# A change to a kernel

A Trainium2 kernel in raw Bass. Each change is traced through the code before it is run; then its result is given, and at the end why.

## The inputs

From the reference program:

~~~python
D_MODEL = 1024
BATCH = 1
SEQ = 512
DEPTH = 1
D_MIX = D_MODEL
D_A = D_MIX // 2
D_B = D_MIX - D_A
CHUNK = 128
H_A = 4
HD_A = D_A // H_A
H_B = 4
HD_B = D_B // H_B
CONV_W = 31
D_FF = 4 * D_MODEL
IN_COLS = 2 * D_A + 2 * D_B
EPS = 1e-6
HEAD_DIM = 64
DSA_HEADS = 8
DIFF_HEADS = 4
DIFF_DIM = 64
IDX_HEADS = 8
IDX_DIM = 64
TOPK_MAX = 256
D_FF_2 = 4 * D_MODEL
ROPE_THETA = 10000.0
Q_BLOCK = 128
NEG = -1e30
DSA_W = DSA_HEADS * HEAD_DIM
DIFF_W = DIFF_HEADS * 2 * DIFF_DIM
MIX_W = DSA_W + DIFF_W
IN_SIZES = (DSA_W, DSA_W, DSA_W,
            IDX_HEADS * IDX_DIM, IDX_DIM, IDX_HEADS,
            DIFF_W, DIFF_W, DIFF_W)
IN_COLS_2 = int(sum(IN_SIZES))
SPLIT_POINTS = tuple(int(v) for v in np.cumsum(IN_SIZES)[:-1])
f32 = jnp.float32
_drawn_inputs = setup_inputs
def setup_inputs(seed=0):
    out = dict(first_inputs(seed))
    for name, value in second_inputs(seed + 1).items():
        if name != "x":
            out[name + "_2"] = value
    return out
def setup_inputs(seed=0):
    import zlib
    import numpy as np
    out = dict(_drawn_inputs(seed))
    spreads = {}
    factors = {'sgu_ln_g': 9.54,
     'sgu_ln_b': 23.607,
     'conv_ln_b': 3.391,
     'g_post_mix_2': 3.989,
     'g_pre_mlp_2': 12.617,
     'g_post_mlp_2': 45.136,
     'g_diff_sub_2': 12.129,
     'lambda_q1_2': 43.528,
     'lambda_k1_2': 200.0,
     'lambda_q2_2': 2.781,
     'sgu_b': 3.059}
    for name, (base, spread) in spreads.items():
        noise = np.random.default_rng([zlib.crc32(name.encode()), seed]).standard_normal(out[name].shape)
        drawn = base * np.exp(spread * noise) if base else spread * noise
        out[name] = __import__('jax').numpy.asarray(drawn.astype(out[name].dtype))
    for name, factor in factors.items():
        out[name] = (out[name] * factor).astype(out[name].dtype)
    return out
~~~

## The kernel

This version passes the check below. Parts that the changes do not touch are left out, as marked.

~~~python
from contextlib import ExitStack
import math
import numpy as np
import concourse.bass as bass
from concourse import mybir
F32 = mybir.dt.float32
F32R = mybir.dt.float32r
ALU = mybir.AluOpType
ACT = mybir.ActivationFunctionType
P = 128
D = 1024
S = 512
KT = D // P
TB = S // P
FF = 4 * D
FT = FF // P
FH = FT // 2
TAPS = 31
PAD = TAPS - 1
HEADS = 8
HD = 64
TOPK = 128
DIFF_HEADS = 4
EPS = 1e-6
NEG = -1e30
TAKEN = -3e38
LAM_INIT = 0.8 - 0.6 * math.exp(0.0)
IDX_SCALE = (8 ** -0.5) * (64 ** -0.5)
ATT_SCALE = 64 ** -0.5
SLOTS = 4
POOL_TILES = 2
C_GLU = 0
C_V = C_GLU + 8
C_U = C_V + 4
C_OUT1 = C_U + 4
C_FF1 = C_OUT1 + 8
C_IDXK = C_FF1 + 4 * FH
C_QI = C_IDXK + 1
C_QD = C_QI + 4
C_KD = C_QD + 4
C_VD = C_KD + 4
C_VA = C_VD + 4
C_QA = C_VA + 4
C_KA = C_QA + 4
C_OUT2 = C_KA + 4
C_FF2 = C_OUT2 + 8
CHUNKS = C_FF2 + 4 * FH
E_V, E_U, E_OUT1 = 8, 12, 16
E_FF1 = E_OUT1 + 16
E_P2 = E_FF1 + 2 * FH
E_VD = E_P2 + 13
E_VA = E_VD + 4
E_QA = E_VA + 4
E_OUT2 = E_QA + 8
E_FF2 = E_OUT2 + 16
DIFF_TILES = DIFF_HEADS * TB
TILES = DIFF_TILES + HEADS * TB
FILL_FROM = 21
STEPS_AFTER = (2, 1, 2, 1, 2, 1, 1, 1)
def pieces_at(n):
    if n < FILL_FROM:
        return range(0)
    doubled = (24, 28, 32, 36)
    first = n - FILL_FROM + sum(d < n for d in doubled)
    return range(first, first + 1 + (n in doubled))
def tile_of(n):
    if n < DIFF_TILES:
        return True, n // TB, n % TB
    return False, (n - DIFF_TILES) // TB, n % TB
def score_tile(n):
    return 2 * n if n < DIFF_TILES else DIFF_TILES + n
COLS = {}
_at = 0
for _name, _n in (("norm1", 8), ("norm2", 8), ("final", 8), ("pre_mix", 8), ("post_mix", 8),
# ... lines 75 to 78 left out
NCOLS = _at
ROW_LNG, ROW_LNB, ROW_BS, ROW_LAM = 0, S, 2 * S, 3 * S
NROWS = 3 * S + 4 * HD
def build(nc, a):
    ctx = ExitStack()
    with ctx:
        place = [nc.sbuf_base + (-nc.sbuf_base) % 64]
        def size(shape):
            return 4 * int(np.prod(shape[1:]))
        def at(name, shape, dt, offset):
            return nc.alloc_sbuf_tensor_at(name, shape, dt, offset=offset)
        def sb(name, shape, dt=F32):
            offset = place[0]
            place[0] += size(shape) + (-size(shape)) % 32
            return at(name, shape, dt, offset)
        def sem(name):
            return ctx.enter_context(nc.semaphore(name))
        x = sb("x", [P, KT, S])
        xh = sb("xh", [P, KT, S], F32R)
# ... lines 98 to 113 left out
        ss = sb("ss", [P, S])
# ... lines 115 to 146 left out
        vd = at("vd", [P, TB, 512], F32, ul_at + 8192)
# ... lines 148 to 150 left out
        ym = at("ym", [P, KT, S], F32, uh_at + 8192)
# ... lines 152 to 161 left out
        kept = [tmb[0], tmb[1], rb, ss]
        assert behind + 16384 <= nc.sbuf_usable_end, (behind + 16384, nc.sbuf_usable_end)
        bank = [ctx.enter_context(nc.psum_tensor(f"bank{i}", [P, S], F32)) for i in range(8)]
        NB = bank[7]
# ... lines 166 to 169 left out
        high_ready, split_ready, chunk_done = sem("high_ready"), sem("split_ready"), sem("chunk_done")
# ... lines 171 to 174 left out
        xh_ready, xl_ready, sq_ready, sq_added = sem("xh_ready"), sem("xl_ready"), sem("sq_ready"), sem("sq_added")
        evacuated, down_out = sem("evacuated"), sem("down_out")
# ... lines 177 to 187 left out
        natural_done, even_out_done = sem("natural_done"), sem("even_out_done")
# ... lines 189 to 196 left out
        scores_done, shifted, exp_done, probs_ready, turned, pT_ready, pv_done, o_kept = (
            sem("scores_done"), sem("shifted"), sem("exp_done"), sem("probs_ready"), sem("turned"),
            sem("pT_ready"), sem("pv_done"), sem("o_kept"))
# ... lines 200 to 202 left out
        def col(name, k, n=1):
            return cols[:, COLS[name] + k:COLS[name] + k + n]
# ... lines 205 to 247 left out
            def high(c):
                nc.gpsimd.tensor_scalar(wh[c][:], raw[c][:], 1.0, 1.0, ALU.mult, ALU.mult).then_inc(high_ready, 1)
            def low(c):
                nc.gpsimd.tensor_tensor(wl[c][:], raw[c][:], wh[c][:].bitcast(F32), ALU.subtract
                                        ).then_inc(split_ready, 1)
# ... lines 253 to 260 left out
            def split_rounds(first, last):
                with pool.Fori(first, last) as i:
                    for c in range(SLOTS):
                        pool.wait_ge(raw_loaded[c], i * 16 + 16)
                        pool.wait_ge(chunk_done, i * SLOTS + (c - SLOTS + 1))
                        pool.sem_inc(slot_open, 1)
                        high(c)
                        pool.wait_ge(high_ready, i * SLOTS + (c + 1))
                        low(c)
            def split_chunk(n):
                pool.wait_ge(raw_loaded[n % SLOTS], 16 * (n // SLOTS + 1))
                pool.wait_ge(chunk_done, n - SLOTS + 1)
                high(n % SLOTS)
                pool.wait_ge(high_ready, n + 1)
                low(n % SLOTS)
            def glu(j):
                pool.wait_ge(sig_ready, j + 1)
                pool.wait_ge(glu_ready, j)
                nc.gpsimd.tensor_tensor(gpad[:, j, PAD:], gpad[:, j, PAD:], tmb[j][:], ALU.mult).then_inc(glu_ready, 1)
            def head_low(h):
                pool.wait_ge(mixb_high, h + 1)
                nc.gpsimd.tensor_tensor(ul[:, 4 + h], tmb[2 + h % 2][:], uh[:, 4 + h].bitcast(F32), ALU.subtract
                                        ).then_inc(mixb_low, 1)
            def v_shift():
                for t in range(TB):
                    pool.wait_ge(v_gained, t + 1)
                    nc.gpsimd.tensor_tensor(vg[:, t], vg[:, t], rows[:, ROW_LNB:ROW_LNB + S], ALU.add
                                            ).then_inc(v_done, 1)
# ... lines 289 to 311 left out
        def _(pe):
            mm = nc.tensor.matmul
            def three(out, wh_, wl_, mh, ml, start, stop):
                mm(out, wh_, mh, start=start, stop=False)
                mm(out, wh_, ml, start=False, stop=False)
                return mm(out, wl_, mh, start=False, stop=stop)
            def chunk_transposed(s, out, mh, ml, operand=None, tiles0=0, start=True, stop=True, halfway=None):
                for k in range(8):
                    if operand is not None:
                        pe.wait_ge(operand[0], operand[1] + k + 1)
                    ks = slice(k * P, k * P + P)
                    last = three(out, wh[s][:, ks], wl[s][:, ks], mh[:, tiles0 + k], ml[:, tiles0 + k],
                                 start and k == 0, stop and k == 7)
                    if k == 3 and halfway is not None:
                        halfway()
                last.then_inc(chunk_done, 1)
# ... lines 328 to 362 left out
            def norm_sums(i, src, which, ready, count, src2=None):
                if i >= 1:
                    pe.wait_ge(bc_used, i)
                pe.wait_ge(ready, count)
                for t in range(TB):
                    last = mm(NB[:, t:t + 1], src[:, t * P:t * P + P], inv[:, which:which + 1], start=True, stop=True)
                if src2 is not None:
                    for t in range(TB):
                        last = mm(NB[:, 4 + t:5 + t], src2[:, t * P:t * P + P], inv[:, which:which + 1],
                                  start=True, stop=True)
                last.then_inc(sums_done, 1)
            def norm_spread(i):
                pe.wait_ge(diag_ready, i + 1)
                mm(NB[:], ones[:], diag[:].rearrange("p a b -> p (a b)"), start=True, stop=True).then_inc(bc_done, 1)
            def conv_center(h):
                if h:
                    pe.wait_ge(cm_ready, h)
                pe.wait_ge(conv_step, (h + 1) * TAPS)
                mm(bank[4][:], center[:], conv_a[:, h % 2], start=True, stop=False)
                mm(bank[4][:], center[:], conv_o[:, h % 2], start=False, stop=True).then_inc(centered, 1)
            def mix_tokens(h):
                if h == 0:
                    pe.wait_ge(sguw_masked, 1)
                    pe.wait_ge(v_done, TB)
                if h >= 2:
                    pe.wait_ge(mix_used, h - 1)
                out = bank[5 + h % 2]
                for c in range(TB):
                    mm(out[:, c * P:c * P + P], vg[:, c, h * P:h * P + P], sguw[:, h], start=True, stop=False)
                    last = mm(out[:, c * P:c * P + P], ones[0:1, :], rows[0:1, ROW_BS + h * P:ROW_BS + h * P + P],
                              start=False, stop=True)
                last.then_inc(mixed, 1)
# ... lines 395 to 418 left out
            def out1(side, m, ks):
                n = C_OUT1 + 4 * side + m
                pe.wait_ge(split_ready, n + 1)
                for o in range(2):
                    out = 2 * m + o
                    b = (0, 1, 2, 3, 5, 6, 2, 3)[out] if side else out % 4
                    if ks[0] == 0 and side and m == 2:
                        pe.wait_ge(mix_used, 4)
                    elif ks[0] == 0:
                        pe.wait_ge(evacuated, E_OUT1 + (out + 5 if side else out - 3))
                    for k in ks:
                        pe.wait_ge((mixa_low, mixb_low)[side], k + 1)
                        ws = slice(k * 256 + o * P, k * 256 + o * P + P)
                        last = three(bank[b][:], wh[n % SLOTS][:, ws], wl[n % SLOTS][:, ws],
                                     uh[:, 4 * side + k], ul[:, 4 * side + k], k == 0, k == 3)
                if ks[-1] == 3:
                    last.then_inc(chunk_done, 1)
            for m in range(4):
                out1(0, m, range(4))
# ... lines 438 to 494 left out
            def project(n, u, operand=None):
                pe.wait_ge(split_ready, n + 1)
                pe.wait_ge(evacuated, E_P2 + u - 3)
                chunk_transposed(n % SLOTS, bank[u % 4][:], xh, xl, operand=operand)
            def logits(i0):
                for i in range(i0, i0 + 4):
                    tb, h = 1 + i // HEADS, i % HEADS
                    N = (tb + 1) * P
# ... lines 503 to 512 left out
                    mm(bank[4 + i % 4][:, 0:N], qi[r, h // 2, tb * P:tb * P + P], ki[r, 0:N],
                       start=True, stop=True).then_inc(logit_done, 1)
            project(C_IDXK, 0, operand=(xl_ready, 2 * KT))
            norm_sums(6, ss, 0, sq_added, 4 * KT, src2=ss2)
# ... lines 517 to 523 left out
            for t in range(TB):
                last = nc.tensor.transpose(bank[6][:, t * 32:t * 32 + 32], tmp[3][64:96, t * P:t * P + P],
                                           ident[64:96, 64:96])
            last.then_inc(wi_transposed, 1)
            project(C_QI + 3, 4)
            project(C_QD, 5)
# ... lines 530 to 535 left out
            def scores(n):
                diff, h, tb = tile_of(n)
                N = (tb + 1) * P
# ... lines 539 to 546 left out
                for g in ((2 * h, 2 * h + 1) if diff else (h,)):
# ... lines 548 to 551 left out
                    mm(bank[4 + i % 2][:, 0:N], q[r, g // 2, tb * P:tb * P + P], k[r, g // 2, 0:N],
                       start=True, stop=True).then_inc(scores_done, 1)
            def turn(n):
                diff, h, tb = tile_of(n)
                pe.wait_ge(probs_ready, n + 1)
                if n == DIFF_TILES:
                    pe.wait_ge(evacuated, E_OUT2)
                elif n:
                    pe.wait_ge(pT_ready, n if diff else n - 1)
                out = bank[3 if diff or n % 2 else 0]
                for j in range(tb + 1):
                    last = nc.tensor.transpose(out[:, j * P:j * P + P], probs[2 * (n % 3)][:, j * P:j * P + P], ident[:])
                last.then_inc(turned, 1)
            def values(n):
                diff, h, tb = tile_of(n)
                if diff:
                    out, v, cs = bank[6][:], vd, slice(h * P, h * P + P)
                    if tb == 0 and h:
                        pe.wait_ge(o_kept, h)
                else:
                    pair = h // 2
                    out = bank[(1, 6)[pair % 2]][64 * (h % 2):64 * (h % 2) + 64]
                    v, cs = va, slice(h * HD, h * HD + HD)
                    if tb == 0 and h == 2:
                        pe.wait_ge(o_kept, DIFF_HEADS)
                    elif tb == 0 and h % 2 == 0 and h:
                        pe.wait_ge(xl_ready, 3 * KT + 4 + pair - 1)
                pe.wait_ge(pT_ready, n + 1)
                for j in range(tb + 1):
                    last = mm(out[:, tb * P:tb * P + P], v[:, j, cs], pT[n % 2][:, j * P:j * P + P],
                              start=j == 0, stop=j == tb)
                last.then_inc(pv_done, 1)
            def out2_part(o, k, slot, out):
                pe.wait_ge(xl_ready, 3 * KT + (k + 4) % 8 + 1)
                ws = slice(k % 4 * 256 + o % 2 * P, k % 4 * 256 + o % 2 * P + P)
                return three(out[:], wh[slot][:, ws], wl[slot][:, ws], xh[:, k], xl[:, k], k % 4 == 0, k % 4 == 3)
            def out2_piece(piece):
                o, k = divmod(piece, 4)
                n = C_OUT2 + o // 2
                if k == 0:
# ... lines 592 to 595 left out
                    if o >= 2:
                        pe.wait_ge(evacuated, E_OUT2 + o - 1)
                last = out2_part(o, 4 + k, n % SLOTS, bank[(2, 7)[o % 2]])
                if k == 3:
                    last.then_inc(chunk_done if o % 2 else even_out_done, 1)
            def step(n):
                if n + 2 <= DIFF_TILES:
                    scores(n + 2)
                if DIFF_TILES < n + 3 < TILES:
                    scores(n + 3)
                for piece in pieces_at(n):
                    out2_piece(piece)
                if 0 <= n < TILES:
                    turn(n)
                if n >= 1:
                    values(n - 1)
                if n % 4 == 1 and 1 <= n // 4 <= DIFF_HEADS:
                    h = n // 4 - 1
                    norm_sums(8 + h, sq[h % 2], 1, head_sq, 5 + h)
                if n % 4 == 3 and 1 <= n // 4 <= DIFF_HEADS:
                    norm_spread(8 + n // 4 - 1)
            step(-2)
            step(-1)
            n = 0
            for c, steps in enumerate(STEPS_AFTER):
                pe.wait_ge(split_ready, C_QA + c + 1)
                pe.wait_ge(evacuated, E_QA + max(c - 2, 0))
                chunk_transposed((C_QA + c) % SLOTS, bank[c % 3][:], xh, xl)
                for _ in range(steps):
                    step(n)
                    n += 1
            for m in range(n, TILES + 1):
                step(m)
            def out2(m, ks):
                n = C_OUT2 + 4 + m
                pe.wait_ge(split_ready, n + 1)
                if m == 1 and ks[0] == 0:
                    pe.wait_ge(evacuated, E_OUT2 + 8)
                for o in (2 * m, 2 * m + 1):
                    if m >= 2:
                        pe.wait_ge(evacuated, E_OUT2 + 8 + o - 3)
                    for k in ks:
                        last = out2_part(o, k, n % SLOTS, bank[o % 4])
                if ks[-1] == 3:
                    last.then_inc(chunk_done, 1)
            out2(0, range(3))
            out2(1, range(3))
            out2(0, range(3, 4))
            out2(1, range(3, 4))
            out2(2, range(4))
            out2(3, range(4))
            norm_sums(12, ss, 0, sq_added, 5 * KT)
            norm_spread(12)
            feed_forward(C_FF2, E_FF2, 16, 4 * KT, 2 * FH, 13, 6 * KT, True)
            pe.wait_ge(bc_used, 14)
            pe.wait_ge(sq_added, 7 * KT - 1)
            pe.wait_ge(sq_ready, 7 * KT)
            for t in range(TB):
                ts = slice(t * P, t * P + P)
                mm(NB[:, t:t + 1], ss[:, ts], inv[:, 0:1], start=True, stop=False)
                last = mm(NB[:, t:t + 1], sq[1][:, ts], inv[:, 0:1], start=False, stop=True)
            last.then_inc(sums_done, 1)
            norm_spread(14)
        @block.scalar
        def _(act):
            A = nc.scalar.activation
            act.dma_start(cols[:], a["cols"]).then_inc(cols_loaded, 16)
            def norm_sd(i):
                act.wait_ge(sums_done, i + 1 if i < 7 else i)
                A(sd[:, 0:TB], NB[:, 0:TB], ACT.Sqrt, bias=eps[:]).then_inc(sd_ready, 1)
            def norm_rb(i, out, first=None):
                act.wait_ge(bc_done, i + 1)
                if first is not None:
                    act.wait_ge(*first)
                A(out[:], NB[:], ACT.Copy).then_inc(bc_used, 1)
            squares = [0]
            def square(src, scale=1.0):
                i = squares[0]
                if i >= 2:
                    act.wait_ge(sq_added, i - 1)
                A(sq[i % 2][:], src, ACT.Square, scale=scale).then_inc(sq_ready, 1)
                squares[0] += 1
            act.wait_ge(cols_loaded, 16)
            act.wait_ge(consts_ready, 11)
            for k in range(KT):
                act.wait_ge(x_loaded[k], 16)
                A(xh[:, k], x[:, k], ACT.Copy, scale=col("norm1", k)).then_inc(xh_ready, 1)
                square(x[:, k])
            act.dma_start(sguw[:], a["sguw"]).then_inc(sguw_loaded, 16)
# ... lines 685 to 687 left out
            def sigmoid(j):
                act.wait_ge(evacuated, 2 * j + 2)
                A(tmb[j][:], tmp[j][:], ACT.Sigmoid).then_inc(sig_ready, 1)
            def head_in(h):
                act.wait_ge(centered, h + 1)
                if h >= 2:
                    act.wait_ge(bc_used, h)
                    act.wait_ge(sums_done, h)
                A(cm[:, h % 2], bank[4][:], ACT.Copy).then_inc(cm_ready, 1)
                act.wait_ge(cm_ready, h + 1)
                if h < 2:
                    act.wait_ge(sq_added, KT)
                A(sq[h % 2][:], cm[:, h % 2], ACT.Square).then_inc(head_sq, 1)
            def head_out(h):
                act.wait_ge(bc_used, h + 2)
                if h >= 2:
                    act.wait_ge(mixb_low, h - 1)
                else:
                    act.wait_ge(glu_ready, h + 3)
                A(tmb[2 + h % 2][:], tmp[2 + h % 2][:], ACT.Silu, scale=col("conv_g", h), bias=col("conv_lb", h)
                  ).then_inc(silu_ready, 1)
                act.wait_ge(silu_ready, h + 1)
                A(uh[:, 4 + h], tmb[2 + h % 2][:], ACT.Copy).then_inc(mixb_high, 1)
            def u_gelu(j):
                act.wait_ge(evacuated, E_U + j + 1)
                A(ug[:, j], tmp[j % 2][:], ACT.Gelu).then_inc(u_ready, 1)
            def v_gelu(t):
                if t < 3:
                    act.wait_ge(natural_done, t + 1)
                else:
                    act.wait_ge(chunk_done, C_V + 4)
                A(vg[:, t], bank[t][:], ACT.Gelu, scale=rn1[:, t:t + 1]).then_inc(evacuated, 1)
            def a_high(h):
                act.wait_ge(mix_used, h + 1)
                A(uh[:, h], tmb[h % 2][:], ACT.Copy).then_inc(mixa_high, 1)
            sigmoid(0)
            sigmoid(1)
# ... lines 725 to 751 left out
            for k in range(KT):
                act.wait_ge(evacuated, E_OUT1 + 8 + k + 1)
                A(xh[:, k], x[:, k], ACT.Copy, scale=col("norm2", k)).then_inc(xh_ready, 1)
                if k == 0:
                    act.wait_ge(sums_done, 5)
# ... lines 757 to 761 left out
            def hidden(e0, u0):
                for h in range(2):
                    with act.Fori(0, FH // 4) as r:
                        for c in range(4):
                            act.wait_ge(evacuated, r * 4 + (e0 + h * FH + c + 1))
                            if u0 or h:
                                act.wait_ge(ul_ready, r * 4 + (u0 + h * FH + c - 3))
                            A(tmb[c][:], tmp[c][:], ACT.Square).then_inc(square_ready, 1)
                            A(uh[:, bass.ds(r * 4 + c, 1), :].rearrange("p a n -> p (a n)"), tmp[c][:], ACT.Square
                              ).then_inc(uh_ready, 1)
            hidden(E_FF1, 0)
            act.wait_ge(gain_ready, 1)
            for k in range(KT):
                act.wait_ge(down_out, 8 + k + 1)
                A(xh[:, k], x[:, k], ACT.Copy, scale=fgp[:, k:k + 1]).then_inc(xh_ready, 1)
                square(x[:, k])
                square(x[:, k], scale=col("final", k))
# ... lines 779 to 785 left out
            def move_rope(g, dst, m):
                act.wait_ge(rope_ready, g + 1)
                for hh in range(4):
                    for part in range(2):
                        p0 = 64 * (hh % 2) + 32 * part
                        act.dma_start(dst[p0:p0 + 32, 2 * m + hh // 2], ropey[32 * hh:32 * hh + 32, g % 2, part]
                                      ).then_inc(rope_moved[g % 2], 16)
# ... lines 793 to 796 left out
            act.wait_ge(wi_transposed, 1)
            A(wnat[:].rearrange("p a b -> p (a b)"), bank[6][:, 0:P], ACT.Copy).then_inc(wnat_ready, 1)
            move_rope(0, qi, 0)
            move_rope(1, qi, 1)
            def relu(i0):
                for i in range(i0, i0 + 4):
                    N = (2 + i // HEADS) * P
                    act.wait_ge(logit_done, i + 1)
                    if i >= 4:
                        act.wait_ge(score_step, i - 3)
                    else:
                        act.wait_ge(sq_added, 4 * KT)
                    A(relus[i % 4][:, 0:N], bank[4 + i % 4][:, 0:N], ACT.Relu).then_inc(relu_out, 1)
            def natural(dst, n0, before):
                for t in range(TB):
                    if t < 3:
                        act.wait_ge(natural_done, before + t + 1)
                    else:
                        act.wait_ge(chunk_done, n0 + 4)
                    A(dst[:, t], bank[(1 + t) % 4][:], ACT.Copy, scale=rn1[:, t:t + 1]).then_inc(evacuated, 1)
            relu(0)
            move_rope(2, qd, 0)
# ... lines 819 to 828 left out
            def exp(n):
                diff, h, tb = tile_of(n)
                N = (tb + 1) * P
                for e in range(2 if diff else 1):
                    slot = 2 * (n % 3) + e
                    act.wait_ge(shifted, score_tile(n) + e + 1)
                    A(probs[slot][:, 0:N], probs[slot][:, 0:N], ACT.Exp, scale=-1.0, bias=soft[:, slot:slot + 1],
                      accum_out=soft[:, 8 + slot:9 + slot]).then_inc(exp_done, 1)
            def keep_turned(n):
                diff, h, tb = tile_of(n)
                N = (tb + 1) * P
                act.wait_ge(turned, n + 1)
                if n >= 2:
                    act.wait_ge(pv_done, n - 1)
                else:
                    act.wait_ge(score_step, 24)
                A(pT[n % 2][:, 0:N], bank[3 if diff or n % 2 else 0][:, 0:N], ACT.Copy).then_inc(pT_ready, 1)
            def keep_output(h):
                act.wait_ge(pv_done, 4 * (h + 1))
                if h == 0:
                    act.wait_ge(ki_moved, 64)
                    act.wait_ge(rope_ready, 6)
                if h >= 2:
                    act.wait_ge(sums_done, 6 + h)
                A(kept[h][:], bank[6][:], ACT.Copy).then_inc(o_kept, 1)
                act.wait_ge(o_kept, h + 1)
                A(sq[h % 2][:], kept[h][:], ACT.Square).then_inc(head_sq, 1)
            def step(n):
                if 0 <= n < TILES:
                    keep_turned(n)
                if n + 2 < TILES:
                    exp(n + 2)
                for piece in pieces_at(n):
                    o, k = divmod(piece, 4)
                    if k == 3:
                        if o % 2:
                            act.wait_ge(chunk_done, C_OUT2 + o // 2 + 1)
                        else:
                            act.wait_ge(even_out_done, o // 2 + 1)
                        A(ym[:, o], bank[(2, 7)[o % 2]][:], ACT.Copy).then_inc(evacuated, 1)
                if n % 4 == 0 and 1 <= n // 4 <= DIFF_HEADS:
                    keep_output(n // 4 - 1)
                if n % 4 == 1 and 1 <= n // 4 <= DIFF_HEADS:
                    norm_sd(8 + n // 4 - 1)
                if DIFF_TILES + 2 <= n < DIFF_TILES + 6:
                    h = n - DIFF_TILES - 2
                    act.wait_ge(chunk_done, C_OUT2)
                    act.wait_ge(bc_used, 9 + h)
                    A(xh[:, 4 + h], kept[h][:], ACT.Copy).then_inc(xh_ready, 1)
                if n > DIFF_TILES and n % 8 == 0:
                    pair = (n - DIFF_TILES) // 8 - 1
                    act.wait_ge(pv_done, n)
                    A(xh[:, pair], bank[(1, 6)[pair % 2]][:], ACT.Copy).then_inc(xh_ready, 1)
            step(-2)
            step(-1)
            n = 0
            for c, steps in enumerate(STEPS_AFTER):
                for _ in range(steps):
                    step(n)
                    n += 1
                if c == 7:
                    step(n)
                    n += 1
                if c % 2:
                    if c == 5:
                        act.wait_ge(logit_done, 24)
                    move_rope(6 + c // 2, (qa, ka)[c // 4], c // 2 % 2)
            for m in range(n, TILES + 1):
                step(m)
            for k in range(KT):
                act.wait_ge(evacuated, E_OUT2 + 8 + k + 1)
                if k == 0:
                    act.wait_ge(sums_done, 11)
                square(ym[:, k])
                if k == KT - 1:
                    norm_sd(12)
                A(ym[:, k], ym[:, k], ACT.Copy, scale=col("post_mix", k)).then_inc(ym_gained, 1)
            norm_rb(12, rb, first=(y_scaled, 1))
            for k in range(KT):
                act.wait_ge(x4_step, k + 1)
                A(xh[:, k], x[:, k], ACT.Copy, scale=col("pre_mlp", k)).then_inc(xh_ready, 1)
                square(x[:, k])
            norm_sd(13)
            norm_rb(13, rb)
            hidden(E_FF2, 2 * FH)
            for k in range(KT):
                act.wait_ge(down_out, 24 + k + 1)
                square(y[:, k])
                if k < KT - 1:
                    A(y[:, k], y[:, k], ACT.Copy, scale=col("post_mlp", k)).then_inc(y_gained, 1)
            norm_sd(14)
            A(y[:, KT - 1], y[:, KT - 1], ACT.Copy, scale=col("post_mlp", KT - 1)).then_inc(y_gained, 1)
            norm_rb(14, rb, first=(result_step, 2))
        @block.vector
        def _(dve):
            V = nc.vector
            chain = [0]
            def link(ins):
                chain[0] += 1
                ins.then_inc(dve_chain, 1)
                dve.wait_ge(dve_chain, chain[0])
            def mul(out, p, q):
                return V.tensor_tensor(out, p, q, ALU.mult)
            squares = [0]
            lows = [0]
            def add_square(acc, first):
                i = squares[0]
                dve.wait_ge(sq_ready, i + 1)
                if first:
                    V.tensor_copy(acc[:], sq[i % 2][:]).then_inc(sq_added, 1)
                else:
                    dve.wait_ge(sq_added, i)
                    V.tensor_tensor(acc[:], acc[:], sq[i % 2][:], ALU.add).then_inc(sq_added, 1)
                squares[0] += 1
            def low_part(k, src, gain):
                dve.wait_ge(xh_ready, lows[0] + 1)
                V.scalar_tensor_tensor(out=xl[:, k], in0=src, scalar=gain, in1=xh[:, k].bitcast(F32),
                                       op0=ALU.mult, op1=ALU.subtract).then_inc(xl_ready, 1)
                lows[0] += 1
            def low_of(k, src):
                dve.wait_ge(xh_ready, lows[0] + 1)
                V.tensor_tensor(xl[:, k], src, xh[:, k].bitcast(F32), ALU.subtract).then_inc(xl_ready, 1)
                lows[0] += 1
            def spread(i, r):
                if i:
                    dve.wait_ge(bc_done, i)
                V.tensor_tensor(diag[:], ident[:].unsqueeze(1).to_broadcast([P, TB, P]),
                                r.unsqueeze(2).to_broadcast([P, TB, P]), ALU.mult).then_inc(diag_ready, 1)
            def norm_diag(i, keep=None):
                dve.wait_ge(sd_ready, i + 1)
                if i:
                    dve.wait_ge(diag_ready, i)
                link(V.reciprocal(rn[:, 0:TB], sd[:, 0:TB]))
                if keep is not None:
                    link(V.tensor_copy(keep[:], rn[:, 0:TB]))
                spread(i, rn[:, 0:TB])
# ... lines 965 to 971 left out
            def value(j):
                dve.wait_ge(chunk_done, C_GLU + 2 * j + 1)
                mul(gpad[:, j, PAD:], bank[(2 * j) % 4][:], rb[:]).then_inc(evacuated, 1)
            def gate(j):
                dve.wait_ge(chunk_done, C_GLU + 2 * j + 2)
                mul(tmp[j][:], bank[(2 * j + 1) % 4][:], rb[:]).then_inc(evacuated, 1)
            def glu(j):
                dve.wait_ge(sig_ready, j + 1)
                mul(gpad[:, j, PAD:], gpad[:, j, PAD:], tmb[j][:]).then_inc(glu_ready, 1)
            steps = [0]
            def conv(taps):
                for i in range(steps[0], steps[0] + taps):
                    j, t = divmod(i, TAPS)
                    if t == 0:
                        dve.wait_ge(glu_ready, j + 1)
                        if j >= 2:
                            dve.wait_ge(centered, j - 1)
                    acc = (conv_o if t % 2 else conv_a)[:, j % 2]
                    src = gpad[:, j, t:t + S]
                    w = col("conv_w", j * TAPS + t)
                    if t == 0:
                        ins = V.tensor_scalar(acc, src, w, col("conv_b", j), ALU.mult, ALU.add)
                    elif t == 1:
                        ins = V.tensor_scalar(acc, src, w, None, ALU.mult)
                    else:
                        dve.wait_ge(conv_step, i - 1)
                        ins = V.scalar_tensor_tensor(out=acc, in0=src, scalar=w, in1=acc, op0=ALU.mult, op1=ALU.add)
                    ins.then_inc(conv_step, 1)
                steps[0] += taps
            def u_scale(j):
                dve.wait_ge(chunk_done, C_U + j + 1)
                dve.wait_ge(evacuated, E_U)
                if j >= 2:
                    dve.wait_ge(u_ready, j - 1)
                else:
                    dve.wait_ge(sig_ready, 4)
                mul(tmp[j % 2][:], bank[j % 4][:], rb[:]).then_inc(evacuated, 1)
            def head_scale(h):
                dve.wait_ge(bc_done, h + 2)
                if h >= 2:
                    dve.wait_ge(silu_ready, h - 1)
                mul(tmp[2 + h % 2][:], cm[:, h % 2], NB[:]).then_inc(bc_used, 1)
            def head_low(h):
                dve.wait_ge(mixb_high, h + 1)
                dve.wait_ge(mixb_low, h)
                V.tensor_tensor(ul[:, 4 + h], tmb[2 + h % 2][:], uh[:, 4 + h].bitcast(F32), ALU.subtract
                                ).then_inc(mixb_low, 1)
            def v_moments(t):
                dve.wait_ge(evacuated, E_V + t + 1)
                link(V.bn_stats(stats[:, t, 0:6], vg[:, t]))
                V.bn_aggr(mvs[:, t, 0:2], stats[:, t, 0:6]).then_inc(v_stats, 1)
            def v_factors():
                dve.wait_ge(v_std, 1)
                link(V.reciprocal(mvs[:, :, 3:4], mvs[:, :, 2:3]))
                link(mul(mvs[:, :, 5:6], mvs[:, :, 0:1], mvs[:, :, 3:4]))
                V.tensor_scalar(mvs[:, :, 4:5], mvs[:, :, 5:6], -1.0, None, ALU.mult).then_inc(v_factor, 1)
            def v_gain(t):
                dve.wait_ge(v_normed, t + 1)
                mul(vg[:, t], vg[:, t], rows[:, ROW_LNG:ROW_LNG + S]).then_inc(v_gained, 1)
            def gated(h):
                dve.wait_ge(mixed, h + 1)
                dve.wait_ge(u_ready, h + 1)
                if h >= 2:
                    dve.wait_ge(mixa_low, h - 1)
                mul(tmb[h % 2][:], bank[5 + h % 2][:], ug[:, h]).then_inc(mix_used, 1)
            def gated_low(h):
                dve.wait_ge(mixa_high, h + 1)
                V.tensor_tensor(ul[:, h], tmb[h % 2][:], uh[:, h].bitcast(F32), ALU.subtract).then_inc(mixa_low, 1)
            def out1(k, side):
                dve.wait_ge(chunk_done, C_OUT1 + 4 * side + k // 2 + 1)
                if side:
                    dve.wait_ge(evacuated, E_OUT1 + KT)
                b = (0, 1, 2, 3, 5, 6, 2, 3)[k] if side else k % 4
                V.tensor_tensor(x[:, k], bank[b][:], x[:, k], ALU.add).then_inc(evacuated, 1)
            value(0)
            gate(0)
# ... lines 1048 to 1085 left out
            u_scale(3)
            conv(2)
            gated(0)
            gated(1)
            gated_low(0)
            gated(2)
            gated_low(1)
            gated(3)
            conv(1)
            gated_low(2)
            gated_low(3)
            rest = 4 * TAPS - steps[0]
            conv(rest - 16)
            out1(0, 0)
            out1(1, 0)
            norm_diag(3)
            conv(4)
            out1(2, 0)
            out1(3, 0)
            head_scale(2)
            conv(8)
            out1(4, 0)
            out1(5, 0)
            conv(4)
            out1(6, 0)
            out1(7, 0)
            norm_diag(4)
            head_scale(3)
            head_low(3)
            for k in range(0, KT, 2):
                for j in (k, k + 1):
                    out1(j, 1)
                for j in (k, k + 1):
                    low_part(j, x[:, j], col("norm2", j))
                    add_square(ss, j == 0)
            norm_diag(5)
            dve.wait_ge(bc_used, 6)
            def hidden(h, e0, u0, up0):
                with dve.Fori(0, FH // 4) as r:
                    for c in range(4):
                        dve.wait_ge(chunk_done, r * 4 + (up0 + c + 1))
                        if u0 or h:
                            dve.wait_ge(uh_ready, r * 4 + (u0 + h * FH + c - 3))
                        V.scalar_tensor_tensor(out=tmp[c][:], in0=bank[c][:], scalar=0.0, in1=rb[:], op0=ALU.max,
                                               op1=ALU.mult).then_inc(evacuated, 1)
                        dve.wait_ge(uh_ready, r * 4 + (u0 + h * FH + c + 1))
                        V.tensor_tensor(ul[:, bass.ds(r * 4 + c, 1), :].rearrange("p a n -> p (a n)"), tmb[c][:],
                                        uh[:, bass.ds(r * 4 + c, 1), :].rearrange("p a n -> p (a n)").bitcast(F32),
                                        ALU.subtract).then_inc(ul_ready, 1)
            def down_loop(dn0, acc, add, done0):
                with dve.Fori(0, 4) as r:
                    for o in range(2):
                        dve.wait_ge(chunk_done, r * 4 + (dn0 + 2 * o + 2))
                        dst = acc[:, bass.ds(r * 2 + o, 1), :].rearrange("p a n -> p (a n)")
                        if add:
                            V.tensor_tensor(dst, bank[4 + o][:], dst, ALU.add).then_inc(down_out, 1)
                        else:
                            V.tensor_copy(dst, bank[4 + o][:]).then_inc(down_out, 1)
            def down_tile(k, dn0, acc, done0):
                dve.wait_ge(chunk_done, dn0 + 2 * k + 2)
                dve.wait_ge(down_out, done0)
                V.tensor_tensor(acc[:, k], bank[4 + k % 2][:], acc[:, k], ALU.add).then_inc(down_out, 1)
            hidden(0, E_FF1, 0, C_FF1)
            down_loop(C_FF1 + FH, x, True, 0)
            hidden(1, E_FF1, 0, C_FF1 + 2 * FH)
            link(V.tensor_scalar(diff_gain[:], col("diff_g", 0), 1.0 - LAM_INIT, None, ALU.mult))
            mul(fgp[:], col("final", 0, 8), col("pre_mix", 0, 8)).then_inc(gain_ready, 1)
            dve.wait_ge(gain_ready, 1)
            for k in range(KT):
# ... lines 1155 to 1182 left out
            dve.wait_ge(lam_dots, 2)
            dve.wait_ge(chunk_done, C_IDXK + 1)
            b0 = bank[0]
            link(mul(tmp[0][0:32, :], b0[0:32, :], cosr[0:32, :]))
# ... lines 1187 to 1189 left out
            link(mul(tmp[1][0:32, :], b0[0:32, :], sinr[0:32, :]))
            V.tensor_tensor(tmb[1][0:32, :], tmp[0][0:32, :], tmp[1][0:32, :], ALU.add).then_inc(ki_ready, 1)
            V.scalar_tensor_tensor(out=tmp[3][64:96, :], in0=b0[64:96, :], scalar=IDX_SCALE, in1=rb[64:96, :],
                                   op0=ALU.mult, op1=ALU.mult).then_inc(evacuated, 1)
            def rope_first(g, n, first):
                dve.wait_ge(chunk_done, n + 1)
                if g:
                    dve.wait_ge(rope_ready, g)
                else:
                    dve.wait_ge(ki_ready, 1)
                mul(tmp[0][:], first[:], cosr[:]).then_inc(rope_step, 1)
                mul(tmb[3][:], first[:], sinr[:]).then_inc(evacuated, 1)
            def rope_second(g, n, second):
                dve.wait_ge(chunk_done, n + 2)
                mul(tmp[1][:], second[:], sinr[:]).then_inc(rope_step, 1)
                mul(tmp[2][:], second[:], cosr[:]).then_inc(evacuated, 1)
            def rope_join(g, out0):
                if g >= 2:
                    dve.wait_ge(rope_moved[g % 2], 128 * (g // 2))
                dve.wait_ge(rope_step, 3 * g + 2)
                V.tensor_tensor(ropey[:, g % 2, 0], tmp[0][:], tmp[1][:], ALU.subtract).then_inc(rope_step, 1)
                dve.wait_ge(evacuated, out0 + 2)
                dve.wait_ge(rope_step, 3 * g + 3)
                V.tensor_tensor(ropey[:, g % 2, 1], tmp[2][:], tmb[3][:], ALU.add).then_inc(rope_ready, 1)
            def early_rope(g):
                rope_first(g, C_QI + 2 * g, bank[(2 * g + 1) % 4])
                rope_second(g, C_QI + 2 * g, bank[(2 * g + 2) % 4])
                rope_join(g, E_P2 + 1 + 2 * g)
            def index_scores(i0):
                for i in range(i0, i0 + 4):
                    tb, h = 1 + i // HEADS, i % HEADS
                    N = (tb + 1) * P
# ... lines 1222 to 1235 left out
            def top(rounds):
                for _ in range(rounds):
                    for q in range(3):
                        N = (q + 2) * P
# ... lines 1240 to 1242 left out
                    for q in range(3):
                        N = (q + 2) * P
# ... lines 1245 to 1270 left out
            def shift(n):
                diff, h, tb = tile_of(n)
                N = (tb + 1) * P
# ... lines 1274 to 1283 left out
            def normalise(n):
                diff, h, tb = tile_of(n)
                N = (tb + 1) * P
# ... lines 1287 to 1291 left out
                if diff:
# ... lines 1293 to 1296 left out
                    V.scalar_tensor_tensor(out=p, in0=probs[slot + 1][:, 0:N], scalar=soft[:, f + 2:f + 3],
                                           in1=p, op0=ALU.mult, op1=ALU.add).then_inc(probs_ready, 1)
                else:
                    dve.wait_ge(exp_done, score_tile(n) + 1)
                    link(V.reciprocal(soft[:, f:f + 1], soft[:, 8 + slot:9 + slot]))
                    V.tensor_scalar(p, p, soft[:, f:f + 1], None, ALU.mult).then_inc(probs_ready, 1)
            def step(n):
                if 0 <= n < TILES:
                    normalise(n)
                if n + 2 < TILES:
                    shift(n + 2)
                if n % 4 == 2 and 1 <= n // 4 <= DIFF_HEADS:
                    norm_diag(8 + n // 4 - 1)
                if n % 4 == 0 and 2 <= n // 4 <= DIFF_HEADS + 1:
                    h = n // 4 - 2
                    dve.wait_ge(bc_done, 9 + h)
                    V.scalar_tensor_tensor(out=kept[h][:], in0=kept[h][:], scalar=diff_gain[:], in1=NB[:],
                                           op0=ALU.mult, op1=ALU.mult).then_inc(bc_used, 1)
                if DIFF_TILES + 3 <= n < DIFF_TILES + 7:
                    h = n - DIFF_TILES - 3
                    dve.wait_ge(bc_used, 9 + h)
                    low_of(4 + h, kept[h][:])
                if n > DIFF_TILES + 8 and n % 8 == 1:
                    pair = (n - DIFF_TILES) // 8 - 1
                    low_of(pair, bank[(1, 6)[pair % 2]][:])
            step(-2)
            step(-1)
            n = 0
            for c, steps in enumerate(STEPS_AFTER):
                for _ in range(steps):
                    step(n)
                    n += 1
                g = 6 + c // 2
                if c % 2:
                    rope_second(g, C_QA + c - 1, bank[c % 3])
                    if c == 7:
                        step(n)
                        n += 1
                    rope_join(g, E_QA + c - 1)
                else:
                    rope_first(g, C_QA + c, bank[c % 3])
                    top(1)
                if c == 6:
                    dve.wait_ge(top_step, marks[0])
                    for tb in range(1, TB):
                        N = (tb + 1) * P
                        V.tensor_scalar(work[:, tb, 0:N], work[:, tb, 0:N], TAKEN / 2, NEG, ALU.is_gt, ALU.mult
                                        ).then_inc(top_step, 1)
                    dve.wait_ge(top_step, marks[0] + 3)
            for m in range(n, TILES + 1):
                step(m)
            low_of(3, bank[6][:])
            dve.wait_ge(evacuated, E_OUT2 + 8)
            for k in range(KT):
                dve.wait_ge(chunk_done, C_OUT2 + 4 + k // 2 + 1)
                V.tensor_tensor(ym[:, k], bank[k % 4][:], ym[:, k], ALU.add).then_inc(evacuated, 1)
                if k:
                    add_square(ss, k == 1)
            add_square(ss, False)
            norm_diag(12)
            dve.wait_ge(bc_done, 13)
            dve.wait_ge(ym_gained, 1)
            mul(ym[:, 0], ym[:, 0], NB[:]).then_inc(y_scaled, 1)
            for k in range(KT):
                dve.wait_ge(y_scaled, k + 1)
                V.tensor_tensor(x[:, k], x[:, k], ym[:, k], ALU.add).then_inc(x4_step, 1)
                if k:
                    low_part(k - 1, x[:, k - 1], col("pre_mlp", k - 1))
                    add_square(ss, k == 1)
            dve.wait_ge(x4_step, KT)
            low_part(KT - 1, x[:, KT - 1], col("pre_mlp", KT - 1))
# ... lines 1368 to 1380 left out
            for k in range(0, KT - POOL_TILES, 2):
# ... lines 1382 to 1385 left out
                for j in (k, k + 1):
                    dve.wait_ge(result_step, k + j + 1)
                    V.tensor_tensor(x[:, j], x[:, j], y[:, j], ALU.add).then_inc(result_step, 1)
def kernel(**inputs):
    import concourse.bacc as bacc
# ... lines 1391 to 1393 left out
    def columns(v):
        return np.reshape(v, (-1, P)).T
    def tiles(w, n):
        k, m = w.shape
        return w.reshape(k // P, P, m // n, n).transpose(2, 1, 0, 3).reshape(m // n, P, -1)
    def natural(w):
        return w.reshape(4, 2, P, 512).transpose(0, 2, 1, 3).reshape(4, P, 1024)
    def halves(w):
        return w.reshape(D, 2, 4, 2, 32).transpose(0, 1, 3, 2, 4).reshape(D, 512)
    def down(w):
        return w.reshape(2, 2, 8, P, 8, P).transpose(0, 4, 1, 3, 2, 5).reshape(2, 16, P, 1024)
    def feed_forward(w_up, w_down):
        up, dn = tiles(w_up, P).reshape(2, FH, P, 1024), down(w_down)
        return [up[0], dn[0], up[1], dn[1]]
# ... lines 1408 to 1427 left out
    arrays = {
# ... lines 1429 to 1433 left out
        "cos": np.tile(np.cos(angle), (4, 1)),
        "sin": np.tile(np.sin(angle), (4, 1)),
# ... lines 1436 to 1439 left out
    a = {n: nc.dram_tensor(n, v.shape, mybir.dt.from_np(v.dtype), kind="ExternalInput").ap()
         for n, v in arrays.items()}
    a["out"] = nc.dram_tensor("out", (KT, P, S), F32, kind="ExternalOutput").ap()
# ... lines 1443 to 1446 left out
~~~

## The check

Each version is built for the chip and then run in the instruction-level simulator with its race detector on. The run must end, and the outputs must be finite and agree with the reference within bounds. A version can fail by a data race, a semaphore race, a deadlock, NaN or inf, wrong values, a read of memory that it has not written, or a refusal by the build. The simulator fills memory that was never written with NaN and refuses most reads of bytes that still belong to an earlier tile.

## Change 1, to the kernel above

~~~diff
--- before.py
+++ after.py
@@ -565,15 +565,17 @@
             def values(n):
                 diff, h, tb = tile_of(n)
                 if diff:
-                    out, v, cs = bank[6][:], vd, slice(h * P, h * P + P)
-                    if tb == 0 and h:
+                    out, v, cs = bank[1 if h == 3 else 6][:], vd, slice(h * P, h * P + P)
+                    if tb == 0 and h == 3:
+                        pe.wait_ge(evacuated, E_OUT2)
+                    elif tb == 0 and h:
                         pe.wait_ge(o_kept, h)
                 else:
                     pair = h // 2
-                    out = bank[(1, 6)[pair % 2]][64 * (h % 2):64 * (h % 2) + 64]
+                    out = bank[(6, 1)[pair % 2]][64 * (h % 2):64 * (h % 2) + 64]
                     v, cs = va, slice(h * HD, h * HD + HD)
-                    if tb == 0 and h == 2:
-                        pe.wait_ge(o_kept, DIFF_HEADS)
+                    if tb == 0 and h in (0, 2):
+                        pe.wait_ge(o_kept, 3 if h == 0 else 4)
                     elif tb == 0 and h % 2 == 0 and h:
                         pe.wait_ge(xl_ready, 3 * KT + 4 + pair - 1)
                 pe.wait_ge(pT_ready, n + 1)
@@ -636,8 +638,8 @@
                         pe.wait_ge(evacuated, E_OUT2 + 8 + o - 3)
                     for k in ks:
                         last = out2_part(o, k, n % SLOTS, bank[o % 4])
-                if ks[-1] == 3:
-                    last.then_inc(chunk_done, 1)
+                    if ks[-1] == 3:
+                        last.then_inc(chunk_done if o % 2 else even_out_done, 1)
             out2(0, range(3))
             out2(1, range(3))
             out2(0, range(3, 4))
@@ -850,7 +852,7 @@
                     act.wait_ge(rope_ready, 6)
                 if h >= 2:
                     act.wait_ge(sums_done, 6 + h)
-                A(kept[h][:], bank[6][:], ACT.Copy).then_inc(o_kept, 1)
+                A(kept[h][:], bank[1 if h == 3 else 6][:], ACT.Copy).then_inc(o_kept, 1)
                 act.wait_ge(o_kept, h + 1)
                 A(sq[h % 2][:], kept[h][:], ACT.Square).then_inc(head_sq, 1)
             def step(n):
@@ -878,7 +880,7 @@
                 if n > DIFF_TILES and n % 8 == 0:
                     pair = (n - DIFF_TILES) // 8 - 1
                     act.wait_ge(pv_done, n)
-                    A(xh[:, pair], bank[(1, 6)[pair % 2]][:], ACT.Copy).then_inc(xh_ready, 1)
+                    A(xh[:, pair], bank[(6, 1)[pair % 2]][:], ACT.Copy).then_inc(xh_ready, 1)
             step(-2)
             step(-1)
             n = 0
@@ -1098,26 +1100,39 @@
             conv(rest - 16)
             out1(0, 0)
             out1(1, 0)
+            conv(5)
             norm_diag(3)
             conv(4)
             out1(2, 0)
             out1(3, 0)
             head_scale(2)
-            conv(8)
+            conv(5)
             out1(4, 0)
             out1(5, 0)
-            conv(4)
+            conv(2)
             out1(6, 0)
             out1(7, 0)
             norm_diag(4)
             head_scale(3)
             head_low(3)
-            for k in range(0, KT, 2):
-                for j in (k, k + 1):
-                    out1(j, 1)
-                for j in (k, k + 1):
-                    low_part(j, x[:, j], col("norm2", j))
-                    add_square(ss, j == 0)
+            def x1_low(k):
+                low_part(k, x[:, k], col("norm2", k))
+            for k in range(4):
+                out1(k, 1)
+            x1_low(0)
+            x1_low(1)
+            add_square(ss, True)
+            out1(4, 1)
+            out1(5, 1)
+            add_square(ss, False)
+            for k in range(2, 6):
+                x1_low(k)
+                add_square(ss, False)
+            out1(6, 1)
+            out1(7, 1)
+            for k in (6, 7):
+                x1_low(k)
+                add_square(ss, False)
             norm_diag(5)
             dve.wait_ge(bc_used, 6)
             def hidden(h, e0, u0, up0):
@@ -1318,7 +1333,7 @@
                     low_of(4 + h, kept[h][:])
                 if n > DIFF_TILES + 8 and n % 8 == 1:
                     pair = (n - DIFF_TILES) // 8 - 1
-                    low_of(pair, bank[(1, 6)[pair % 2]][:])
+                    low_of(pair, bank[(6, 1)[pair % 2]][:])
             step(-2)
             step(-1)
             n = 0
@@ -1345,10 +1360,13 @@
                     dve.wait_ge(top_step, marks[0] + 3)
             for m in range(n, TILES + 1):
                 step(m)
-            low_of(3, bank[6][:])
+            low_of(3, bank[1][:])
             dve.wait_ge(evacuated, E_OUT2 + 8)
             for k in range(KT):
-                dve.wait_ge(chunk_done, C_OUT2 + 4 + k // 2 + 1)
+                if k % 2:
+                    dve.wait_ge(chunk_done, C_OUT2 + 4 + k // 2 + 1)
+                else:
+                    dve.wait_ge(even_out_done, 4 + k // 2 + 1)
                 V.tensor_tensor(ym[:, k], bank[k % 4][:], ym[:, k], ALU.add).then_inc(evacuated, 1)
                 if k:
                     add_square(ss, k == 1)
~~~

### Trace

1. The diff in order.
   - `values`: diff head 3 moves from bank 6 to bank 1 with a wait on `evacuated >= E_OUT2`. The later pairs swap banks, (1, 6) to (6, 1). Waits on `o_kept` become 3 for h = 0 and 4 for h = 2.
   - `out2` (PE): the increment moves inside the `o` loop; even `o` feeds `even_out_done`, odd `o` feeds `chunk_done`.
   - `keep_output` (ACT): head 3 is read from bank 1.
   - ACT copy into `xh[:, pair]`: bank swap.
   - DVE: the conv taps are redistributed; `out1`, `low_part` and `add_square` are reordered.
   - DVE `low_of(pair, ...)`: bank swap; the last call reads `bank[1]`.
   - DVE final `ym` loop: even k waits on `even_out_done`.

2. Diff head 3 on bank 1. Earlier users of bank 1 are the query/key chunks `bank[c % 3]` with c = 1, 4, 7. `STEPS_AFTER` sums to 11, so all eight chunks are issued before step 11 on PE. `values(12)` (h = 3, tb = 0) is in step 13. Its wait is E_OUT2 = E_QA + 8, which counts all eight rope evacuations. Could other increments reach that count early? The next printed producers on `evacuated` are the `ym` copies, whose first piece is at n = 21, so no.

3. Can that wait deadlock? DVE's `rope_second` for c = 7 precedes its steps 11, 12 and 13. PE's `turn(13)` already needs `probs_ready >= 14`, from DVE step 13. The wait is met by then.

4. Head 3 out of bank 1. ACT's `keep_output(3)` at step 16 waits `pv_done >= 16` and reads bank 1, agreeing with the writer. `turn` uses banks 0 and 3, `scores` 4 and 5, pieces 2 and 7, so nothing else printed takes bank 1 during that time.

5. Pair 0 (heads 0 and 1, tiles 16 to 23) on bank 6. Its first write waits `o_kept >= 3`: heads 0, 1 and 2 have been copied out of bank 6. Head 3 is not there. Pair 1 (h = 2, tile 24) on bank 1 waits `o_kept >= 4`, which is head 3's copy. Both reuses are ordered.

6. Pair 2 (h = 4) on bank 6 waits `xl_ready >= 3*KT + 5`. Four of the counts past 3*KT are the kept heads (DVE steps 19 to 22), the fifth is `low_of(0)` at step 25. `low_of` itself waits for the ACT copy's `xh_ready`, so both readers of pair 0 are finished. Pair 3 (h = 6) on bank 1 waits 3*KT + 6, which includes `low_of(1)`. Ordered.

7. Who next writes pair 3's bank? Pair 3 is tiles 40 to 47, accumulated in bank 1, and `values(47)` is in PE step 48, the last step. Its readers are `A(xh[:, pair], bank[(6, 1)[pair % 2]][:], ACT.Copy)` at ACT n = 48 after `act.wait_ge(pv_done, n)`, then DVE `low_of(3, bank[1][:])`, which raises `xl_ready` to 3*KT + 8.
   - After step 48, PE runs `out2(0, range(3))`: `for o in (2 * m, 2 * m + 1)` gives o = 0 and 1, on `bank[o % 4]`, banks 0 and 1.
   - For o = 1, k = 0 it writes bank 1 with `start` true. The question is which wait holds that write behind pair 3's two readers.

8. The waits before that write, with numbers.
   - `split_ready >= C_OUT2 + 5`: Pool's split of a weight chunk. It waits on raw loads and on `chunk_done` of older chunks; `chunk_done` never follows the reads of bank 1.
   - `evacuated`: asked only for `m == 1` and `m >= 2`; nothing for m = 0.
   - `out2_part`: `xl_ready >= 3*KT + (k + 4) % 8 + 1`, so k = 0, 1, 2 give 5, 6, 7 past 3*KT. The passes for o = 0 have already required 7. Count 7 is `low_of(2)`, pair 2, done at DVE step 41.
   - Count 8, the one that means pair 3 is read, is asked only at k = 3, in `out2(0, range(3, 4))`, after bank 1 has been overwritten for k = 0, 1 and 2.

9. Does an omitted line order it? `out2` and `out2_part` are printed whole. The missing lines of `out2_piece` sit under `if k == 0`. The last piece is 31 (o = 7, k = 3) at n = 48, and its k = 0 piece was earlier, at n = 46. All of `out2_piece` comes before `values(47)` in PE's program, so no wait there can mean that pair 3, not yet finished, has been read. In the earlier arrangement bank 1 held pair 2, which count 7 covers; the swap puts pair 3 there.

10. The overlap itself. PE's `values(47)` raises `pv_done` to 48 and PE moves on. ACT starts its copy of bank 1 only after that increment, and DVE reads after ACT's copy completes. PE's write to bank 1 follows a few matmuls on bank 0. The Trainium skill's PSUM page says a TensorE write against a ScalarE or VectorE read of one bank and quadrant must be guarded by a semaphore and is not arbitrated by the hardware. Here PE's write and both reads are on all four quadrants of bank 1, unordered.

11. The `even_out_done` counts. Pieces with o = 0, 2, 4, 6 give 1 to 4; `out2` with o = 0, 2, 4, 6 gives 5 to 8. DVE waits `4 + k // 2 + 1`, that is 5, 6, 7, 8 for even k. Odd o still gives one `chunk_done` per chunk, so the slot accounting stays whole. All increments come from PE in program order. No fault here.

12. The conv split. Before: 4 + 8 + 4 = 16; after: 5 + 4 + 5 + 2 = 16, so `rest - 16` still totals 124 taps, and `head_scale(3)` still follows them. At `rest - 16`, conv stands at 108, past head 2's 93, so `norm_diag(3)` and `head_scale(2)` are not starved.

13. The x1 reorder. `x1_low(1)` needs ACT's second `xh` copy, which follows `square` 0; that square's buffer was freed by earlier sums. `x1_low(3)` needs `square` 2, which needs the first `add_square`, already issued. PE's m = 3 outputs on banks 2 and 3 need `evacuated` for k = 2 and 3, done early. `low_part` and `add_square` each stay in ascending order. The omitted ACT lines after `k == 0` are not decided on. No cycle appears in the printed lines.

14. Weighing. The bank swaps in `values`, `keep_output` and the pair copies agree with one another. The fault met is pair 3 left in bank 1 while `out2(0, range(3))` writes that bank, with no semaphore between. It does not depend on a rare schedule, since count 7 was reached steps earlier. Wrong values could follow, but the race detector should report the unordered accesses first, so a data race is forecast.

Verdict before the run: it fails with a data race (chance of passing: 4 in 100).

### Result

The version failed with a data race.

~~~text
PsumBankConflict: PSUM bank conflict (core 0): Activation READ(bank1) and the earlier PE WRITE(bank1) both use PSUM bank 1, partitions 0-31, and nothing orders them: the earlier instruction is PE instruction #3354 and engine Activation is only synchronized with PE instructions through #3336.
Prior Instruction I-3692 :  PE Matmult out=[dt.float32@bank1_set:[[512, 128], [1, 512]]] in=[dt.float32r@xh_50_set+1024:[[4096, 128], [1, 512]], dt.float32r@wl1_61_set+640:[[1024, 128], [1, 128]]] start_tensor_calc=False stop_tensor_calc=False tile_size=(128, 128) tile_position=(0, 0) 
Current Instruction I-5571 : ACT Activation wait:S[pv_done]>=48 out=[dt.float32r@xh_50_set+1536:[[4096, 128], [1, 512]]] in=[dt.float32@bank1_set:[[512, 128], [1, 512]], 0, 1, 0] func=ActivationFunctionType.Copy  update:S[xh_ready]++1
~~~

## Trying a fix

Steps 7 to 10 found it: I-5571 (`pv_done>=48`, xh +1536) is pair 3's copy; I-3692, weight offset +640, is `out2` o = 1, k = 2. Bank 6 holds pair 2, whose readers count 7 covers, so o = 1 moves there.

~~~diff
--- before.py
+++ after.py
@@ -638,5 +638,5 @@
                         pe.wait_ge(evacuated, E_OUT2 + 8 + o - 3)
                     for k in ks:
-                        last = out2_part(o, k, n % SLOTS, bank[o % 4])
+                        last = out2_part(o, k, n % SLOTS, bank[(0, 6, 2, 3)[o % 4]])
                     if ks[-1] == 3:
                         last.then_inc(chunk_done if o % 2 else even_out_done, 1)
@@ -1368,5 +1368,5 @@
                 else:
                     dve.wait_ge(even_out_done, 4 + k // 2 + 1)
-                V.tensor_tensor(ym[:, k], bank[k % 4][:], ym[:, k], ALU.add).then_inc(evacuated, 1)
+                V.tensor_tensor(ym[:, k], bank[(0, 6, 2, 3)[k % 4]][:], ym[:, k], ALU.add).then_inc(evacuated, 1)
                 if k:
                     add_square(ss, k == 1)
~~~

Before o = 1 starts, o = 0 has required `xl_ready` 3*KT + 7, so both readers of pair 2 have left bank 6. For o = 5 the wait `E_OUT2 + 10` covers DVE's read for k = 1. Bank 1 gets no `out2` write; k = 3 requires 4*KT before later work. No count changes. The small risk is a left-out feed-forward line using bank 6, or a later hidden fault. Chance of passing: 92 in 100.

The patched version passed the check.

The run bears out that moving o = 1 off bank 1 ends the conflict; the patched version was not run on a chip. The patch cures the fault: both hunks, writer and reader, go together, and no wait is added, so the first k passes may still run before pair 3 is read. It gives up no part of the change. Another place is a wait for `xl_ready` at 4*KT before o = 1, at the price of that overlap.

## Why change 1 failed

A write to a PSUM bank must be ordered after another engine's reads of the bank's last occupant in the same quadrant. The message itself applies this rule between engines, by bank and partitions. Before the change, pair 2 was that occupant of bank 1, and the `xl_ready` count that `out2_part` already asked covered its readers. The Trainium skill's PSUM page says that such collisions are not arbitrated and give wrong data, so a chip is exposed too (not run).

The trace in hindsight. The forecast was right. Steps 7 and 8 decided it. Step 9 has a wrong number: "its k = 0 piece was earlier, at n = 46". Piece 28 falls at n = 45 (45 - 21 + 4 = 28); the conclusion stands. Step 8's "asked only at k = 3, in `out2(0, range(3, 4))`" is too narrow: later `out2` calls ask it as well; this is the first. Step 13 touches left-out ACT lines, and step 8's account of the Pool split touches left-out Pool lines. The patched version keeps the other edits, which settles the head 3, `even_out_done`, conv and x1 doubts for the simulator.

To carry over. When PSUM banks are swapped between accumulators, find the next writer of each bank after the last accumulator and check that the waits ahead of it order it after the readers of the new occupant, not only after those of the old one.
